# Three-branch gated transformer block with squared-ReLU feed-forward and final normalisation

A Trainium2 kernel in Tile, and a series of changes to it. Each change is traced through the code, then its result is given.

The kernel normalises 1024 tokens, computes two attention branches and one spatial gating branch, gates and merges them, and applies an output projection, a squared-ReLU feed-forward and a final norm. Large products run on TensorE with each fp32 operand split into a high and a low part, three matmuls for each pair, accumulated in PSUM. The output projection and both feed-forward layers use seven block products in place of eight; VectorE forms the block sums in the lines shown, VectorE and GpSimd form the low parts, and ScalarE makes the high parts and the activations. `wp` and `big` hold weight slabs and operands on the right side of SBUF until `bigctx.close()`, after which `pC` takes that memory for five of the `HS` operands. Waits follow from the tiles: a tile takes a slot of its tag at its first write, and the slot comes free when every access to the earlier tile is done.

## The inputs

The reference program's inputs, by name, type and shape:

~~~text
x: float32 [1, 1024, 1024]
attn_norm_g: float32 [1, 1024]
w_in: float32 [1, 1024, 5444]
idx_k_norm_g: float32 [1, 64]
idx_k_norm_b: float32 [1, 64]
sgu_norm_g: float32 [1, 256]
sgu_norm_b: float32 [1, 256]
sgu_w_s: float32 [1, 4, 128, 128]
sgu_b_s: float32 [1, 4, 128]
diff_lambda: float32 [1, 4, 32]
diff_subln_g: float32 [1, 64]
w_branch_a: float32 [1, 256, 1024]
w_branch_b: float32 [1, 256, 1024]
w_branch_c: float32 [1, 256, 1024]
w_out: float32 [1, 1024, 1024]
mlp_norm_g: float32 [1, 1024]
w_ff1: float32 [1, 1024, 4096]
w_ff2: float32 [1, 4096, 1024]
final_norm_g: float32 [1024]
~~~

## The kernel

This version passes the check below. Parts that the changes do not touch are left out, as marked.

~~~python
import math
from contextlib import ExitStack, nullcontext
import concourse.bass as bass
import concourse.tile as tile
from concourse import mybir
from concourse.masks import make_identity
F32 = mybir.dt.float32
F32R = mybir.dt.float32r
BF16 = mybir.dt.bfloat16
F16 = mybir.dt.float16
I32 = mybir.dt.int32
AF = mybir.ActivationFunctionType
ALU = mybir.AluOpType
P = 128
S = 1024
D = 1024
NT = S // P
KC = D // P
D_FF = 4096
TOPK = 256
EPS = 1e-6
NEG = -1e30
LAM_INIT = 0.8 - 0.6 * math.exp(0.0)
INT_MIN = -(2 ** 31)
INT_MAX = 2 ** 31 - 1
GELU_C = math.sqrt(2.0 / math.pi)
O_AQ, O_AK, O_AV, O_IQ, O_IK, O_B, O_CQ, O_CK, O_CV, O_G = (
    0, 256, 512, 768, 1024, 1092, 1604, 1860, 2116, 2372)
IKW = 68
def trunk_kernel(tc, x, attn_g, w_in, ikg, ikb, sgug, sgub, sguw, sgubs, dlam, dsub,
# ... lines 31 to 35 left out
    with ExitStack() as top:
        cst = top.enter_context(tc.tile_pool(name="cst", bufs=1, reuse_waits="tile"))
        bigctx = top.enter_context(ExitStack())
        wp = bigctx.enter_context(tc.tile_pool(name="wp", bufs=1, reuse_waits="tile", side="right"))
        big = bigctx.enter_context(tc.tile_pool(name="big", bufs=4, reuse_waits="tile", side="right"))
        dram = top.enter_context(tc.tile_pool(name="dram", bufs=1, space=bass.MemoryType.DRAM))
        def dma(dst, src):
            nc.sync.dma_start(dst, src)
        spool = [None]
        def small(shape, name, bufs=4, dtype=F32):
            return spool[0].tile(shape, dtype, name=name, tag=name, bufs=bufs)
        def hi(t):
            return t.bitcast(F32)
        def load_slab(pool, src, k0, c0, kc, nb, bufs):
# ... lines 50 to 52 left out
            raw = pool.tile(shape, F32, name="wr", tag="wr" + sz, bufs=br)
            dma(raw, src[k0:k0 + kc * P, c0:c0 + nb].rearrange("(k p) n -> p k n", p=P))
            if bh:
                H = pool.tile(shape, F32R, name="wh", tag="wh" + sz, bufs=bh)
                L = pool.tile(shape, F32R, name="wl", tag="wl" + sz, bufs=bl)
            else:
                HL = pool.tile([P, 2, kc, nb], F32R, name="whl", tag="whl" + sz, bufs=bl)
                H, L = HL[:, 0], HL[:, 1]
# ... lines 61 to 63 left out
        def mm(ps, pairs, gate=None):
            n = len(pairs)
            for i, (st, mv) in enumerate(pairs):
                with tc.issue_after(gate()) if gate else nullcontext():
                    nc.tensor.matmul(ps, st, mv, start=(i == 0), stop=(i == n - 1))
        def split_pairs(chunks):
            pairs = []
            for sh, sl, mh, ml in chunks:
                pairs += [(sh, mh), (sh, ml), (sl, mh)]
            return pairs
        W1 = (2, 3, 3)
        ident = cst.tile([P, P], F32, name="ident")
        make_identity(nc, ident)
        nhalf = cst.tile([P, 8], F32, name="nhalf")
        nc.vector.memset(nhalf, -0.5)
        def rstd_of(ms, shape, name):
            r = small(shape, name)
            nc.gpsimd.tensor_tensor(r, ms, nhalf[:, 0:shape[1]], op=ALU.pow)
            return r
        def rms_apply(xt, gbc, dst, junk):
            ssq = small([P, 1], "ssq")
            nc.scalar.activation(junk, xt, AF.Square, accum_out=ssq)
            ms = small([P, 1], "ms")
            nc.vector.tensor_scalar(ms, ssq, 1.0 / D, EPS, op0=ALU.mult, op1=ALU.add)
            r = rstd_of(ms, [P, 1], "rstd")
            return nc.vector.scalar_tensor_tensor(dst, xt, r, gbc, op0=ALU.mult, op1=ALU.mult)
        def to_T(hn, i, TH, TL, tpool):
            half, c = divmod(i, 4)
            for cg in range(2):
                tp = tpool.tile([P, 4, P], F32, name="tp", tag="tp")
# ... lines 94 to 99 left out
        def big_pair(name):
            Hs = [big.tile([P, 8, 512], F32R, name=name + "H", tag="big") for _ in range(2)]
            Ls = [big.tile([P, 8, 512], F32R, name=name + "L", tag="big") for _ in range(2)]
            return Hs, Ls
        t_g = {z: [dram.tile([P, S], F32, name="t_%s%d" % (z, j)) for j in range(8)] for z in "abc"}
        y_s = {z: [[dram.tile([P, S], F32, name="y_%s%d%d" % (z, l, c)) for c in range(2)] for l in range(2)]
               for z in "abc"}
        wo_s = {n: [dram.tile([2 * P, 512], F32, name="wo_s%d_%d" % (n, kk)) for kk in range(2)] for n in (4, 5, 6, 7)}
        hH, hL = big_pair("h")
        with ExitStack() as ph:
            p1 = ph.enter_context(tc.tile_pool(name="p1", bufs=1, reuse_waits="tile"))
            spool[0] = p1
            pss = ph.enter_context(tc.tile_pool(name="pss", bufs=3, space=bass.MemoryType.PSUM))
            pst = ph.enter_context(tc.tile_pool(name="pst", bufs=2, space=bass.MemoryType.PSUM))
            pso = ph.enter_context(tc.tile_pool(name="pso", bufs=1, space=bass.MemoryType.PSUM))
            psm = ph.enter_context(tc.tile_pool(name="psm", bufs=2, space=bass.MemoryType.PSUM))
            def stk(name, dtype=F32R):
                return p1.tile([P, S], dtype, name=name, tag="stk", bufs=6)
            NE = 4
            def ebuf(name, dtype=F32):
                return p1.tile([P, S], dtype, name=name, tag="E", bufs=NE)
            def eu(name, dtype=F32):
                return p1.tile([P, 1088], dtype, name=name, tag="Eu", bufs=2)
            def ring(tag, bufs, n, dt=F32):
                def f(name, shape=(P, n), dtype=dt):
                    return p1.tile(list(shape), dtype, name=name, tag=tag, bufs=bufs)
                return f
# ... lines 127 to 133 left out
            YW = 2176
            def ybuf(name, dtype=F32R):
                return p1.tile([P, YW], dtype, name=name, tag="y", bufs=2)
            def mmps():
                return psm.tile([P, 512], F32, name="mm", tag="mm")
            def spsum():
                return pss.tile([P, 512], F32, name="S", tag="S")
            def load_cols(c0):
                return [load_slab(wp, w_in, 512 * i, c0, 4, 256, W1) for i in range(2)]
            def load_st(c0):
                return load_slab(wp, w_in, 0, c0, 8, P, W1)
            warm = pt("warm", dtype=BF16)
            nc.vector.memset(warm, 1.0)
            wps = pso.tile([P, 512], F32, name="O", tag="O")
            for _ in range(12):
                nc.tensor.matmul(wps, warm[:, 0:P], warm, start=True, stop=True)
            AHEAD = 2
            xts, normed = [], []
            g_bc = stk("g_bc", F32)
            for i in range(NT):
# ... lines 154 to 156 left out
                if i == 0:
# ... lines 158 to 163 left out
                    for s in range(2):
                        raw = wp.tile([P, 4, 256], F32, name="wr", tag="wr1024", bufs=W1[0])
# ... lines 166 to 183 left out
            def cols(slabs):
                return {k: (slabs[k // 4][0][:, k % 4, :], slabs[k // 4][1][:, k % 4, :]) for k in range(KC)}
            def tok_chunks(i, ws):
                half, c = divmod(i, 4)
                cs = slice(c * P, (c + 1) * P)
                return [(hH[half][:, k, cs], hL[half][:, k, cs]) + ws[k] for k in range(KC)]
            def tr_chunks(half, w, lo=0):
                H, L = w
                return [(H[:, k, :], L[:, k, :], hH[half][:, k, lo:512], hL[half][:, k, lo:512])
                        for k in range(KC)]
            vscr = {"c": dram.tile([4, P, 8, P], F32, name="cvs"), "a": dram.tile([4, P, 8, P], F32, name="avs")}
            def store_v(ps, key, i):
                vt = st2("vt", (P, 4, 2, 64), F32R)
                pv = ps[:, 0:256].rearrange("p (h e) -> p h e", h=4)
                nc.scalar.copy(vt[:, :, 0, :], pv)
                nc.vector.tensor_tensor(vt[:, :, 1, :], pv, hi(vt[:, :, 0, :]), op=ALU.subtract)
                dma(vscr[key].rearrange("h p k e -> p h k e")[:, :, i, :],
                    hi(vt).rearrange("p h l e -> p h (l e)"))
            ikn = sja("ikn", (P, NT, 64), F32)
            wh_sc = p1.tile([P, NT, 4], F32, name="wh_sc")
            mv = p1.tile([P, NT, 2], F32, name="ikmv")
# ... lines 205 to 214 left out
            cm = p1.tile([P, 2 * S], BF16, name="cm")
# ... lines 216 to 222 left out
            sg_bc = p1.tile([P, 256], F32, name="sg_bc")
            sb_bc = p1.tile([P, 256], F32, name="sb_bc")
            dma(sg_bc, sgug[0].partition_broadcast(P))
            dma(sb_bc, sgub[0].partition_broadcast(P))
            subg = p1.tile([P, 1], F32, name="subg")
# ... lines 228 to 232 left out
            neglam = p1.tile([P, 1], F32, name="neglam")
# ... lines 234 to 237 left out
            wT = p1.tile([P, 4, P], F32, name="wsT")
            tp = pst.tile([P, 4, P], F32, name="tp", tag="tp")
# ... lines 240 to 244 left out
            bsT = p1.tile([P, 4], F32, name="bsT")
            tp = pst.tile([P, 4, P], F32, name="tp", tag="tp")
# ... lines 247 to 258 left out
            for g in range(2):
                tp = pst.tile([P, 4, P], F32, name="tp", tag="tp")
# ... lines 261 to 268 left out
            def new_scr(name):
                return [[dram.tile([P, S], F32, name="%s%d%d" % (name, j, l)) for l in range(2)] for j in range(2)]
            def proj_T(c0, scr, lo0=0, gate=None):
                for jt in range(2):
                    w_ = load_st(c0 + jt * P)
                    for half in range(2):
# ... lines 275 to 278 left out
                        H = st2("stH", (P, 512), F32R)
                        L = st2("stL", (P, 512), F32R)
# ... lines 281 to 292 left out
            QT = list(range(2, NT))
# ... lines 294 to 297 left out
            def cmask(i, n):
                return cm[:, S - P * i:S - P * i + n]
            index_mm = []
            def index_head(h):
                j, r = divmod(h, 2)
                Q = stk("iQ")
# ... lines 304 to 328 left out
            M = {}
            NQ = len(QT)
            ON_ACT = (7, 6)
            thr = p1.tile([P, NQ], F32, name="selthr")
            def to_float(K, tag):
                t = small([P, NQ], "selt", 2, I32)
                f = small([P, NQ], tag, 2, I32)
                nc.vector.tensor_scalar(t, K, 31, INT_MAX, op0=ALU.arith_shift_right, op1=ALU.bitwise_and)
                nc.vector.tensor_tensor(f, K, t, op=ALU.bitwise_xor)
                return f
            def sjunk(i):
                return (sja if i in ON_ACT else sjd)("junk")
            def selection():
                for a, i in enumerate(QT):
                    nc.vector.memset(thr[:, a:a + 1], float(P * (i + 1) - TOPK * (2 if i in ON_ACT else 1)))
                K = small([P, NQ], "selK", 1, I32)
# ... lines 345 to 413 left out
            def pv_pair(Pt, j, V, finish):
                O = pso.tile([P, 256], F32, name="O", tag="O")
                last = 2 * j + 1
                for m_ in range(j + 1):
                    blocks = [(kt, q) for kt in (2 * m_, 2 * m_ + 1) for q in range(2) if kt <= 2 * j + q]
                    w = len(blocks) * P
                    tp = pst.tile([P, 4, P], F32, name="tp", tag="tp")
                    order = sorted(range(len(blocks)), key=lambda b: -blocks[b][1])
                    def tr(b):
                        kt, q = blocks[b]
                        return nc.tensor.transpose(tp[:, b, :], Pt[q][:, kt * P:(kt + 1) * P], ident)
# ... lines 425 to 429 left out
                    H = pt("ptH")
                    L = pt("ptL")
# ... lines 432 to 442 left out
            def softmax_tile(logits, n, mask, scale, name):
                E = ebuf(name)
# ... lines 445 to 458 left out
            def c_attention():
                o_s = [dram.tile([P, 4, 256], F32, name="o_s%d" % g) for g in range(2)]
                scale = 32.0 ** -0.5
                for h in range(4):
# ... lines 463 to 472 left out
                    V = stk("cV")
                    dma(hi(V), vscr["c"][h].rearrange("p k e -> p (k e)"))
                    for j in range(4):
# ... lines 476 to 481 left out
                                def logits(a, b, sub=sub, i=i):
                                    ps = spsum()[:, 0:b - a]
                                    nc.tensor.matmul(ps, Qs[sub][:, i * P:(i + 1) * P], Ks[sub][:, a:b],
                                                     start=True, stop=True)
                                    return ps
# ... lines 487 to 500 left out
                        def finish(O, lo, j=j, h=h, r1s=r1s):
                            oT = oa("oT", (64, 256))
                            nc.vector.tensor_tensor(oT, O[0:64, :], lo, op=ALU.add)
                            tp = pst.tile([P, 4, P], F32, name="tp", tag="tp")
# ... lines 505 to 512 left out
                for g in range(2):
                    tps = [pst.tile([P, 4, P], F32, name="tp", tag="tp") for _ in range(2)]
# ... lines 515 to 539 left out
            def sgu():
                def gelu2(ps, dst):
                    sq = g1("gsq")
                    nc.scalar.activation(sq, ps, AF.Square)
                    nc.vector.tensor_scalar(sq, sq, 0.044715, 1.0, op0=ALU.mult, op1=ALU.add)
                    nc.vector.tensor_tensor(sq, sq, ps, op=ALU.mult)
                    nc.scalar.activation(sq, sq, AF.Tanh, scale=GELU_C)
                    nc.vector.scalar_tensor_tensor(dst, sq, 1.0, ps, op0=ALU.add, op1=ALU.mult)
                vs = cols(load_cols(O_B + 256))
                vn_s = [dram.tile([P, 4, 256], F32, name="vn_s%d" % g) for g in range(2)]
# ... lines 550 to 594 left out
            def proj_v(c0, key):
                slabs = cols(load_cols(c0))
                for i in range(NT):
                    ps = mmps()
                    mm(ps[:, 0:256], split_pairs(tok_chunks(i, slabs)))
                    store_v(ps, key, i)
                    yield
            def gate_tile(z, w_, half):
                ps = mmps()
                mm(ps, split_pairs(tr_chunks(half, w_)))
                t = st2("gt")
                nc.scalar.activation(t, ps, AF.Tanh, scale=0.5)
                return t
            def gate_weights(z, j):
                return load_st(O_G + "abc".index(z) * D + j * P)
            EARLY = 4
            def gates(z, n):
                for j in range(n):
                    w_ = gate_weights(z, j)
                    for half in range(2):
                        dma(t_g[z][j][:, half * 512:half * 512 + 512], gate_tile(z, w_, half))
                        yield
            def branch_weights(z, j):
                raw, bH, bL = g1("wr", (P, 2, P)), g1("wh", (P, 2, P), F32R), g1("wl", (P, 2, P), F32R)
                dma(raw, w_br[z][:, j * P:(j + 1) * P].rearrange("(k p) n -> p k n", p=P))
                nc.scalar.copy(bH, raw)
                nc.gpsimd.tensor_tensor(bL, raw, hi(bH), op=ALU.subtract)
                return bH, bL
            def branch_product(t, w_, y, hs):
                (bH, bL), (yH, yL) = w_, y
                ps = mmps()
                mm(ps, split_pairs([(bH[:, k, :], bL[:, k, :], yH[k][:, hs], yL[k][:, hs]) for k in range(2)]))
                nc.vector.scalar_tensor_tensor(t, t, 1.0, ps, op0=ALU.add, op1=ALU.mult)
            def load_y(z, tiles):
                for l in range(2):
                    for c in range(2):
                        dma(hi(tiles[l][c]), y_s[z][l][c])
                return tiles
# ... lines 633 to 659 left out
            def a_attention():
                scale = 64.0 ** -0.5
                for h in range(4):
# ... lines 663 to 671 left out
                    V = stk("aV")
# ... lines 673 to 678 left out
                            def logits(a, b, i=i):
                                ps = spsum()[:, 0:b - a]
                                nc.tensor.matmul(ps, Q[:, i * P:(i + 1) * P], K1[:, a:b], start=True, stop=False)
                                nc.tensor.matmul(ps, Q[:, i * P:(i + 1) * P], K2[:, a:b],
                                                 start=False, stop=True)
                                return ps
# ... lines 685 to 689 left out
                        def finish(O, lo, j=j, rs=rs, jq=jq):
                            yf = oa("yf", (64, 256))
                            yt = [oa("yt", (64, 256), F32R) for _ in range(2)]
                            nc.vector.tensor_tensor(yf, O[0:64, :], lo, op=ALU.add)
                            nc.scalar.copy(yt[0], yf)
                            nc.vector.tensor_tensor(yt[1], yf, hi(yt[0]), op=ALU.subtract)
                            for l in range(2):
                                dma(y_s["a"][l][jq][rs, j * 256:(j + 1) * 256], hi(yt[l]))
                        pv_pair(Pt, j, V, finish)
                        yield
            def chain(*gens):
                for g in gens:
                    yield from g
            done = set()
            def mark(name):
                done.add(name)
                return
                yield
            def zipped(*gens):
                gens = list(gens)
                while gens:
                    for g in list(gens):
                        if next(g, 0) == 0:
                            gens.remove(g)
                        else:
                            yield
            def step(g, n=1):
                for _ in range(n):
                    if next(g, 0) == 0:
                        return False
                return True
            def run_all(g):
                while next(g, 0) is None:
                    pass
            sel = selection()
            PER, count = 2, [0]
            def gate():
                count[0] += 1
                return index_mm[min(count[0] // PER, len(index_mm) - 1)]
# ... lines 729 to 749 left out
            for kk in range(2):
                B = {}
# ... lines 752 to 770 left out
            for raw in raws:
                H, L = [ebuf(nm, F32R).rearrange("p (k n) -> p k n", k=2) for nm in ("waH", "waL")]
# ... lines 773 to 777 left out
            for half in range(2):
                mH[half], mL[half] = [big.tile([P, 8, 512], F32R, name=nm, tag="big") for nm in ("mH", "mL")]
            more = [stk("ta", F32) for _ in range(2)]
            for j in range(8):
                for half in range(2):
# ... lines 783 to 789 left out
                    branch_product(t, wa[j], ya, hs)
                    nc.gpsimd.tensor_tensor(t, t, acc, op=ALU.add)
                    dH = mH[half][:, j, :]
                    nc.scalar.activation(dH, t, AF.Copy, scale=0.5)
                    nc.vector.scalar_tensor_tensor(mL[half][:, j, :], t, 0.5, hi(dH), op0=ALU.mult, op1=ALU.subtract)
        FF_PAIRS = D_FF // (2 * P)
        GROUPS = (4, 4, 4, 4)
        a_s = {n: [dram.tile([P, G, 512], F32, name="a_s%d_%d" % (n, g)) for g, G in enumerate(GROUPS)]
               for n in range(1, 8)}
        pair_at = [(g, i) for g, G in enumerate(GROUPS) for i in range(G)]
        x3_s = [dram.tile([P, D], F32, name="x3_s%d" % i) for i in range(NT)]
        with ExitStack() as ph:
            pC0 = ph.enter_context(tc.tile_pool(name="pC0", bufs=1, reuse_waits="tile"))
            def room(n, name, shape=(P, 2, 4, 512), dtype=F32R):
                return (pC0 if n < 3 else pC).tile(list(shape), dtype, name=name, tag="HS%d" % n)
            ptctx = ph.enter_context(ExitStack())
            pT = ptctx.enter_context(tc.tile_pool(name="pT", bufs=1, reuse_waits="tile"))
            def t8(name):
                return pT.tile([P, 4, 512], F32, name=name, tag="t8", bufs=4)
            def w1_cols(t, kh, e):
                for j in range(2):
                    c0 = (2 * j + e) * P
                    dma(t[:, :, j * P:(j + 1) * P],
                        w_ff1[512 * kh:512 * kh + 512, c0:c0 + P].rearrange("(k p) n -> p k n", p=P))
                return t.rearrange("p k (j n) -> p k j n", j=2)
            pA = ptctx.enter_context(tc.tile_pool(name="pA", bufs=1, reuse_waits="tile"))
            def weight_split(src, i, eng):
                W = pA.tile([P, 2, 4, 2, P], F32R, name="WS", tag="WS%d" % (i % 3))
                nc.scalar.copy(W[:, 0], src)
                eng.tensor_tensor(W[:, 1], src, hi(W[:, 0]), op=ALU.subtract)
                return W[:, 0], W[:, 1]
            def sum_tile(name):
                return pA.tile([P, 4, 2, P], F32, name=name, tag=name)
            x3 = []
            for i in range(3):
                two = pA.tile([P, 2, D], F32, name="x3", tag="WS%d" % i)
                x3 += [two[:, 0], two[:, 1]]
            x3 += [pA.tile([P, D], F32, name="x3", tag=tag) for tag in ("T1", "T2")]
            with ExitStack() as pw:
                p2 = pw.enter_context(tc.tile_pool(name="p2", bufs=1, reuse_waits="tile"))
                spool[0] = p2
                psm = pw.enter_context(tc.tile_pool(name="psm2", bufs=4, space=bass.MemoryType.PSUM))
                def mmps(tag, shape=(P, 512)):
                    return psm.tile(list(shape), F32, name=tag, tag=tag)
                gm = p2.tile([P, D], F32, name="gm")
                for i in range(NT):
                    dma(x3[i], x[i * P:(i + 1) * P, :])
                dma(gm, mlp_g[0].partition_broadcast(P))
                def token_tile(i, hn):
                    half, c = divmod(i, 4)
                    cs = slice(c * P, (c + 1) * P)
                    for cg in range(2):
                        tp = mmps("x", (P, 4, P))
                        for k in range(4):
                            nc.tensor.transpose(tp[:, k, :], hn[:, (4 * cg + k) * P:(4 * cg + k + 1) * P], ident)
                        if half == 0:
                            dH, dL = HS[cg + 1][:, 0, :, cs], HS[cg + 1][:, 1, :, cs]
                            nc.scalar.copy(dH, tp)
                            nc.vector.tensor_tensor(dL, tp, hi(dH), op=ALU.subtract)
                            if cg == 0:
                                nc.gpsimd.tensor_tensor(A11[:, :, cs], hi(dH), hi(dL), op=ALU.add)
                        elif cg == 0:
                            nc.scalar.copy(A21[:, :, cs], tp)
                        else:
                            nc.scalar.copy(A22[:, :, cs], tp)
                            nc.vector.tensor_tensor(S1[:, :, cs], A21[:, :, cs], tp, op=ALU.add)
                ORDER0 = (1, 2, 6, 5, 3, 7, 4)
                X = {n: (mH[half][:, k0:k0 + 4], mL[half][:, k0:k0 + 4])
                     for n, half, k0 in ((1, 0, 0), (2, 0, 4), (4, 1, 4))}
                a21, s1, a11, a12 = t8("a21"), t8("s1"), t8("a11"), t8("a12")
                def whole(dst, half, k0):
                    for a in (0, 2):
                        ks = slice(k0 + a, k0 + a + 2)
                        nc.vector.tensor_tensor(dst[:, a:a + 2], hi(mH[half][:, ks]), hi(mL[half][:, ks]), op=ALU.add)
                def comb(dst, x_, y_, op):
                    for a in (0, 2):
                        nc.vector.tensor_tensor(dst[:, a:a + 2], x_[:, a:a + 2], y_[:, a:a + 2], op=op)
                def parts(n, tile_, src):
                    for a in (0, 2):
                        s_ = slice(a, a + 2)
                        nc.scalar.copy(tile_[:, 0, s_], src[:, s_])
                        nc.vector.tensor_tensor(tile_[:, 1, s_], src[:, s_], hi(tile_[:, 0, s_]), op=ALU.subtract)
                    X[n] = tile_[:, 0], tile_[:, 1]
                def token_sums():
                    whole(a21, 1, 0), whole(s1, 1, 4), comb(s1, a21, s1, ALU.add)
                    whole(a11, 0, 0), comb(a21, a11, a21, ALU.subtract), comb(a11, s1, a11, ALU.subtract)
                    parts(6, room(1, "S2w"), a11)
                    parts(5, room(2, "S1w"), s1)
                    yield
                    whole(a12, 0, 4), comb(a12, a12, a11, ALU.subtract)
                    yield
                    parts(3, big.tile([P, 2, 4, 512], F32R, name="S4w", tag="big"), a12)
                    parts(7, big.tile([P, 2, 4, 512], F32R, name="S3w", tag="big"), a21)
                    yield
                def wo_slab(n, kk):
                    if n in wo_s:
                        return load_slab(wp, wo_s[n][kk], 0, 0, 2, 512, W1)
                    kh, e = {1: (0, 0), 2: (1, 0), 3: (1, 1)}[n]
                    return load_slab(wp, w_out, 512 * kh + 256 * kk, 512 * e, 2, 512, W1)
                pieces = [(n, kk) for n in ORDER0 for kk in range(2)]
                slabs = [wo_slab(*pieces[i]) for i in range(2)]
                sums = token_sums()
                next(sums)
                b0, b2 = [None] * 4, [None] * 4
                HS = {}
                for at, (n, kk) in enumerate(pieces):
                    if at + 2 < len(pieces):
                        slabs.append(wo_slab(*pieces[at + 2]))
                    if at in (1, 4):
                        next(sums)
                    if at == 8:
                        HS.update({n_: room(n_, "HS%d" % n_) for n_ in (1, 2)})
                        early = pT.tile([P, 2, 4, 256], F32, name="early", tag="t8", bufs=4)
                        B11, B12 = w1_cols(early[:, 0], 0, 0), w1_cols(early[:, 1], 0, 1)
                        A11, S1, A21, A22 = [t8(nm) for nm in ("A11", "S1", "A21", "A22")]
                    if at == 13:
                        def wr():
                            return wp.tile([P, 4, 256], F32, name="wr", tag="wr1024", bufs=W1[0])
                        B21 = w1_cols(wr(), 1, 0)
                        T1 = wr().rearrange("p k (j n) -> p k j n", j=2)
                        nc.vector.tensor_tensor(T1, B12, B11, op=ALU.subtract)
                        WS = [weight_split(B11, 0, nc.gpsimd), weight_split(B21, 1, nc.gpsimd)]
                    wH, wL = slabs[at]
                    for c in range(4):
                        if kk == 0 and n == 1:
                            b0[c] = mmps("b0")
                        elif kk == 0 and n in (2, 5):
                            b2[c] = mmps("x")
                        ps = b2[c] if n in (2, 5, 3) else b0[c]
                        cs = slice(c * P, (c + 1) * P)
                        xH, xL = X[n]
                        prs = split_pairs([(xH[:, 2 * kk + k, cs], xL[:, 2 * kk + k, cs], wH[:, k, :], wL[:, k, :])
                                           for k in range(2)])
                        for m_, (st_, mv_) in enumerate(prs):
                            nc.tensor.matmul(ps, st_, mv_, start=(kk == 0 and n in (1, 2, 5) and m_ == 0),
                                             stop=(kk == 1 and m_ == len(prs) - 1), skip_group_check=True)
                        if kk == 0:
                            continue
                        t_, d_ = {1: (0, 0), 2: (0, 0), 6: (0, 1), 3: (0, 1), 5: (1, 1), 7: (1, 1), 4: (1, 0)}[n]
                        i = 4 * t_ + c
                        xs = x3[i][:, d_ * 512:(d_ + 1) * 512]
                        nc.vector.tensor_tensor(xs, xs, ps, op=ALU.add)
                        if n in (3, 4):
                            dma(x3_s[i], x3[i])
                            hn = p2.tile([P, D], F32, name="hn", tag="hn", bufs=2)
                            rms_apply(x3[i], gm, hn, hn)
                            token_tile(i, hn)
            pB = None
            ORDER2 = (1, 2, 6, 5, 7, 3, 4)
            G = GROUPS[0]
            def own(name, shape, dtype=F32):
                return pB.tile([P] + shape, dtype, name=name, tag=name)
            def split_tile(side, i):
                if i % 3 == 2:
                    return own("%sS2" % side, [2, G, 512], F32R)
                return room({"a0": 5, "w0": 7, "a1": 4, "w1": 3}["%s%d" % (side, i % 3)], side + "S")
            araws = {}
            def araw(i):
                if i % 3 == 2:
                    return own("araw2", [G, 512])
                if i % 3 == 0:
                    both = room(6, "araw", (P, 2, G, 512), F32)
                    araws[i], araws[i + 1] = both[:, 0], both[:, 1]
                return araws.pop(i)
            def operands():
                at = 0
                for g in range(len(GROUPS)):
                    B = {}
                    for e in range(2):
                        R = room(1 + e, "w2raw", (P, G, 1024), F32)
                        src = w_ff2[g * G * 2 * P:(g + 1) * G * 2 * P, :].rearrange("(g e p) n -> e p g n", e=2, p=P)
                        dma(R, src[e])
                        for d_ in range(2):
                            B[e, d_] = R[:, :, d_ * 512:(d_ + 1) * 512]
                        yield
                    for n in ORDER2:
                        if n == 6:
                            T1, T2 = own("T1b", [G, 512]), own("T2b", [G, 512])
                        raw = araw(at)
                        dma(raw, a_s[n][g])
                        if n == 6:
                            nc.vector.tensor_tensor(T1, B[0, 1], B[0, 0], op=ALU.subtract)
                            nc.vector.tensor_tensor(T2, B[1, 1], T1, op=ALU.subtract)
                        elif n == 7:
                            nc.vector.tensor_tensor(B[0, 1], B[1, 1], B[0, 1], op=ALU.subtract)
                        elif n == 4:
                            nc.vector.tensor_tensor(B[1, 0], B[1, 0], T2, op=ALU.subtract)
                        src = {1: B[0, 0], 2: B[1, 0], 6: T2 if n == 6 else None, 5: T1 if n == 5 else None,
                               7: B[0, 1], 3: B[1, 1], 4: B[1, 0]}[n]
                        both = []
                        for t, s_, eng in ((split_tile("a", at), raw, nc.vector),
                                           (split_tile("w", at), src, nc.gpsimd)):
                            for i in range(G):
                                nc.scalar.copy(t[:, 0, i], s_[:, i])
                                eng.tensor_tensor(t[:, 1, i], s_[:, i], hi(t[:, 0, i]), op=ALU.subtract)
                            both.append(t)
                        at += 1
                        yield g, n, both
            ops2 = operands()
            ready = []
            with ExitStack() as pa:
                psA = pa.enter_context(tc.tile_pool(name="psA", bufs=8, space=bass.MemoryType.PSUM))
                def bank():
                    return psA.tile([P, 512], F32, name="ff", tag="ff")
                WS.append(weight_split(T1, 2, nc.vector))
                bigctx.close()
                pA2 = pa.enter_context(tc.tile_pool(name="pA2", bufs=1, reuse_waits="tile"))
                pC = ph.enter_context(tc.tile_pool(name="pC", bufs=1, reuse_waits="tile", side="right"))
                for n in (4, 3, 5, 7, 6):
                    HS[n] = room(n, "HS%d" % n)
                def half_op(eng, dst, x_, y_, op):
                    for a in (0, 2):
                        eng.tensor_tensor(dst[:, a:a + 2], x_[:, a:a + 2], y_[:, a:a + 2], op=op)
                def split(dst, src):
                    for a in (0, 2):
                        s_ = slice(a, a + 2)
                        nc.scalar.copy(dst[:, 0, s_], src[:, s_])
                        nc.vector.tensor_tensor(dst[:, 1, s_], src[:, s_], hi(dst[:, 0, s_]), op=ALU.subtract)
                def token_side():
                    for c in range(4):
                        cs = slice(c * P, (c + 1) * P)
                        nc.scalar.copy(HS[5][:, 0, :, cs], S1[:, :, cs])
                        nc.vector.tensor_tensor(HS[5][:, 1, :, cs], S1[:, :, cs], hi(HS[5][:, 0, :, cs]),
                                                op=ALU.subtract)
                    yield
                    half_op(nc.vector, S1, S1, A11, ALU.subtract)
                    split(HS[6], S1)
                    yield
                    half_op(nc.vector, A11, A11, A21, ALU.subtract)
                    split(HS[7], A11)
                    yield
                    split(HS[4], A22)
                    yield
                    half_op(nc.vector, A21, hi(HS[2][:, 0]), hi(HS[2][:, 1]), ALU.add)
                    half_op(nc.vector, A21, A21, S1, ALU.subtract)
                    split(HS[3], A21)
                    yield
                ORDER = (1, 2, 5, 6, 7, 4, 3)
                def load_w1(dp):
                    B = {}
                    for kh in range(2):
                        raw = pA2.tile([P, 4, 512], F32, name="wraw", tag="wraw", bufs=2)
                        dma(raw, w_ff1[512 * kh:512 * kh + 512, dp * 512:dp * 512 + 512]
                            .rearrange("(k p) n -> p k n", p=P))
                        rv = raw.rearrange("p k (j e n) -> p k j e n", j=2, e=2)
                        for e in range(2):
                            B[kh, e] = rv[:, :, :, e, :]
                    return B
                def weight_side(dp):
                    B = load_w1(dp)
                    i = 7 * dp
                    eng = nc.gpsimd if dp else nc.vector
                    if dp == 0:
                        yield from WS
                    else:
                        yield weight_split(B[0, 0], i, eng)
                        yield weight_split(B[1, 0], i + 1, eng)
                    t1 = sum_tile("T1")
                    nc.vector.tensor_tensor(t1, B[0, 1], B[0, 0], op=ALU.subtract)
                    if dp:
                        yield weight_split(t1, i + 2, eng)
                    t2 = sum_tile("T2")
                    nc.vector.tensor_tensor(t2, B[1, 1], t1, op=ALU.subtract)
                    yield weight_split(t2, i + 3, eng)
                    nc.vector.tensor_tensor(B[0, 1], B[1, 1], B[0, 1], op=ALU.subtract)
                    yield weight_split(B[0, 1], i + 4, eng)
                    nc.vector.tensor_tensor(B[1, 0], B[1, 0], t2, op=ALU.subtract)
                    yield weight_split(B[1, 0], i + 5, eng)
                    yield weight_split(B[1, 1], i + 6, eng)
                def ev(name):
                    return pA2.tile([P, 512], F32, name=name, tag="ev", bufs=5)
                def stream():
                    for dp in range(FF_PAIRS // 2):
                        for n, W in zip(ORDER, weight_side(dp)):
                            yield dp, n, W
                ws = stream()
                queue = [next(ws), next(ws)]
                tok = token_side()
                next(tok)
                st = [None, None]
                for step_ in range(7 * FF_PAIRS // 2):
                    nxt = next(ws, None)
                    if nxt is not None:
                        queue.append(nxt)
                    next(tok, None)
                    dp, n, W = queue.pop(0)
                    for j in range(2):
                        if n == 1:
                            st[j] = dict(b0=bank(), b2=None)
                        q = st[j]
                        if n == 5:
                            q["b2"] = bank()
                        ps = bank() if n == 2 else q["b2"] if n in (5, 3) else q["b0"]
                        prs = split_pairs([(W[0][:, k, j, :], W[1][:, k, j, :],
                                            HS[n][:, 0, k, :], HS[n][:, 1, k, :]) for k in range(4)])
                        for m_, (s_, mv_) in enumerate(prs):
                            nc.tensor.matmul(ps, s_, mv_, start=(n in (1, 5, 2) and m_ == 0), stop=(m_ == len(prs) - 1),
                                             skip_group_check=True)
                        def square(c):
                            nc.scalar.activation(c, c, AF.Relu)
                            nc.scalar.activation(c, c, AF.Square)
                        if n in (1, 6, 7):
                            t = ev("u")
                            nc.scalar.copy(t, ps)
                            q[n] = t
                        if n == 2:
                            a4 = q["a4"] = pT.tile([P, 4, 512], F32, name="a4", tag="t8", bufs=4)
                            nc.vector.tensor_tensor(a4[:, 0, :], q[1], ps, op=ALU.add)
                            square(a4[:, 0, :])
                        elif n == 7:
                            nc.vector.tensor_tensor(q["a4"][:, 3, :], q[7], q["b2"], op=ALU.add)
                            square(q["a4"][:, 3, :])
                        elif n == 4:
# ... lines 1103 to 1106 left out
                            s4 = q["s4"] = pT.tile([P, 4, 512], F32, name="s4", tag="t8", bufs=4)
                            nc.vector.tensor_tensor(s4[:, 0, :], a21, a22, op=ALU.add)
                            nc.vector.tensor_tensor(s4[:, 1, :], s4[:, 0, :], a11, op=ALU.subtract)
                            nc.vector.tensor_tensor(s4[:, 2, :], a11, a21, op=ALU.subtract)
                            for n_, src in ((1, a11), (4, a22), (5, s4[:, 0, :]), (6, s4[:, 1, :]), (7, s4[:, 2, :])):
                                dma(a_s[n_][pair_at[2 * dp + j][0]][:, pair_at[2 * dp + j][1], :], src)
                        elif n == 3:
                            a12, s4 = q["a4"][:, 1, :], q["s4"]
                            nc.vector.tensor_tensor(a12, q[6], ps, op=ALU.add)
                            square(a12)
                            nc.vector.tensor_tensor(s4[:, 3, :], a12, s4[:, 1, :], op=ALU.subtract)
                            for n_, src in ((2, a12), (3, s4[:, 3, :])):
                                dma(a_s[n_][pair_at[2 * dp + j][0]][:, pair_at[2 * dp + j][1], :], src)
                    if dp == FF_PAIRS // 2 - 1 and n in (1, 2, 7):
                        ready.append(next(ops2))
            ready = ready[2:]
            ptctx.close()
            pB = ph.enter_context(tc.tile_pool(name="pB", bufs=1, reuse_waits="tile"))
            spool[0] = pB
            psB = ph.enter_context(tc.tile_pool(name="psB", bufs=8, space=bass.MemoryType.PSUM))
            x3 = [pB.tile([P, D], F32, name="x3b_%d" % i) for i in range(NT)]
            gm = pB.tile([P, D], F32, name="gmb")
            last_junk = pB.tile([P, 512], BF16, name="last_junk")
            def next_ops():
                r = next(ops2, 0)
                while r is None:
                    r = next(ops2, 0)
                return r
            half_ms = {}
            def final_half(i, d_):
                xs, gs = x3[i][:, d_ * 512:d_ * 512 + 512], gm[:, d_ * 512:d_ * 512 + 512]
                ssq = small([P, 1], "fsq%d" % d_, NT)
                nc.scalar.activation(last_junk, xs, AF.Square, accum_out=ssq)
                if i not in half_ms:
                    ms = half_ms[i] = small([P, 1], "fms", NT)
                    nc.vector.tensor_scalar(ms, ssq, 1.0 / D, EPS, op0=ALU.mult, op1=ALU.add)
                    nc.gpsimd.tensor_tensor(xs, xs, gs, op=ALU.mult)
                    return
                ms = small([P, 1], "ms")
                nc.vector.scalar_tensor_tensor(ms, ssq, 1.0 / D, half_ms[i], op0=ALU.mult, op1=ALU.add)
                r = rstd_of(ms, [P, 1], "rstd")
                o_ = (1 - d_) * 512
                nc.scalar.activation(x3[i][:, o_:o_ + 512], x3[i][:, o_:o_ + 512], AF.Copy, scale=r)
                nc.vector.scalar_tensor_tensor(xs, xs, r, gs, op0=ALU.mult, op1=ALU.mult)
                dma(out[i * P:(i + 1) * P, :], x3[i])
            ready.append(next_ops())
            b0, b2 = [None] * 4, [None] * 4
            while ready:
# ... lines 1155 to 1164 left out
                for c in range(4):
                    if n in (1, 2, 5):
                        ps = psB.tile([P, 512], F32, name="fo", tag="fo")
# ... lines 1168 to 1186 left out
_INS = ["x", "attn_norm_g", "w_in", "idx_k_norm_g", "idx_k_norm_b", "sgu_norm_g", "sgu_norm_b", "sgu_w_s",
        "sgu_b_s", "diff_lambda", "diff_subln_g", "w_branch_a", "w_branch_b", "w_branch_c", "w_out",
        "mlp_norm_g", "w_ff1", "w_ff2", "final_norm_g"]
_OUTS = [((1, S, D), "float32")]
def kernel(**inputs):
# ... lines 1192 to 1198 left out
    for name in _INS:
        a = _np.ascontiguousarray(inputs[name])
        arrays[f"in_{name}_dram"] = a
        args.append(nc.dram_tensor(f"in_{name}_dram", a.shape, _mybir.dt.from_np(a.dtype), kind="ExternalInput").ap())
    for i, (shape, dtype) in enumerate(_OUTS):
        dt = _mybir.dt.from_np(_np.dtype(dtype))
        args.append(nc.dram_tensor(f"out_{i}_dram", shape, dt, kind="ExternalOutput").ap())
# ... lines 1206 to 1210 left out
~~~

## The check

Each version is built for the chip and then run in the instruction-level simulator with its race detector on. The run must end, and the outputs must be finite and agree with the reference within bounds. A version can fail by a data race (a PSUM bank conflict among them), a semaphore race, a deadlock, NaN or inf, wrong values, a read of memory that it has not written, or a refusal by the build. The simulator fills memory that was never written with NaN and refuses most reads of bytes that still belong to an earlier tile. Tile gives a tile its slot at its first write; tiles of one tag take their slots in the order in which the code first writes them, while other ready work may be reordered; a deadlock over slots is found when the kernel is built.

## Change 1, to the kernel above

~~~diff
--- before.py
+++ after.py
@@ -1040,13 +1040,13 @@
                     i = 7 * dp
                     eng = nc.gpsimd if dp else nc.vector
                     if dp == 0:
+                        t1 = T1
                         yield from WS
                     else:
                         yield weight_split(B[0, 0], i, eng)
                         yield weight_split(B[1, 0], i + 1, eng)
-                    t1 = sum_tile("T1")
-                    nc.vector.tensor_tensor(t1, B[0, 1], B[0, 0], op=ALU.subtract)
-                    if dp:
+                        t1 = sum_tile("T1")
+                        nc.vector.tensor_tensor(t1, B[0, 1], B[0, 0], op=ALU.subtract)
                         yield weight_split(t1, i + 2, eng)
                     t2 = sum_tile("T2")
                     nc.vector.tensor_tensor(t2, B[1, 1], t1, op=ALU.subtract)
~~~

For the first column group, weight_side now takes t1 from the existing T1 tile in wp rather than computing the difference again into sum_tile("T1"). Two things are to be checked: whether T1 keeps its bytes until t2 has read them although bigctx.close() passes wp's memory to pC, and whether T1, built from B12 and B11, equals B[0, 1] minus B[0, 0] in value and layout.

`T1 = wr().rearrange(...)` is the last `wr1024` tile that the code requests, because the final `wo_slab` is loaded at `at == 11`. Nothing in `wp` takes its slot afterwards. Its readers are `weight_split(T1, 2, nc.vector)` and now the subtraction into `t2`, and a `pC` tile over those bytes waits for both. That subtraction needs `B[1, 1]` from `wraw` in `pA2`, and the slot of tag `T2`, which `x3[7]` leaves after its store and `rms_apply`. None of these needs a tile of `pC`, so `t2` is computed first and `T1` keeps its bytes until then.

`w1_cols` copies columns `(2 * j + e) * P` of rows 0 to 511: `B11` starts at columns 0 and 256, `B12` at 128 and 384. `load_w1(0)` takes columns 0 to 511, and its `(j e n)` view steps 256 for `j` and 128 for `e`, so the same columns stand at the same `[k, j, n]`. Both differences are fp32 on VectorE, and no line rewrites `T1`. `t2` receives the same numbers.

Verdict: it passes the check.

Result: the version passed the check.

## Change 2, on top of change 1

~~~diff
--- before.py
+++ after.py
@@ -812,25 +812,13 @@
                     dma(t[:, :, j * P:(j + 1) * P],
                         w_ff1[512 * kh:512 * kh + 512, c0:c0 + P].rearrange("(k p) n -> p k n", p=P))
                 return t.rearrange("p k (j n) -> p k j n", j=2)
-            pA = ptctx.enter_context(tc.tile_pool(name="pA", bufs=1, reuse_waits="tile"))
-            def weight_split(src, i, eng):
-                W = pA.tile([P, 2, 4, 2, P], F32R, name="WS", tag="WS%d" % (i % 3))
-                nc.scalar.copy(W[:, 0], src)
-                eng.tensor_tensor(W[:, 1], src, hi(W[:, 0]), op=ALU.subtract)
-                return W[:, 0], W[:, 1]
-            def sum_tile(name):
-                return pA.tile([P, 4, 2, P], F32, name=name, tag=name)
-            x3 = []
-            for i in range(3):
-                two = pA.tile([P, 2, D], F32, name="x3", tag="WS%d" % i)
-                x3 += [two[:, 0], two[:, 1]]
-            x3 += [pA.tile([P, D], F32, name="x3", tag=tag) for tag in ("T1", "T2")]
             with ExitStack() as pw:
                 p2 = pw.enter_context(tc.tile_pool(name="p2", bufs=1, reuse_waits="tile"))
                 spool[0] = p2
                 psm = pw.enter_context(tc.tile_pool(name="psm2", bufs=4, space=bass.MemoryType.PSUM))
                 def mmps(tag, shape=(P, 512)):
                     return psm.tile(list(shape), F32, name=tag, tag=tag)
+                x3 = [p2.tile([P, D], F32, name="x3_%d" % i) for i in range(NT)]
                 gm = p2.tile([P, D], F32, name="gm")
                 for i in range(NT):
                     dma(x3[i], x[i * P:(i + 1) * P, :])
@@ -903,12 +891,7 @@
                         B11, B12 = w1_cols(early[:, 0], 0, 0), w1_cols(early[:, 1], 0, 1)
                         A11, S1, A21, A22 = [t8(nm) for nm in ("A11", "S1", "A21", "A22")]
                     if at == 13:
-                        def wr():
-                            return wp.tile([P, 4, 256], F32, name="wr", tag="wr1024", bufs=W1[0])
-                        B21 = w1_cols(wr(), 1, 0)
-                        T1 = wr().rearrange("p k (j n) -> p k j n", j=2)
-                        nc.vector.tensor_tensor(T1, B12, B11, op=ALU.subtract)
-                        WS = [weight_split(B11, 0, nc.gpsimd), weight_split(B21, 1, nc.gpsimd)]
+                        B21 = w1_cols(wp.tile([P, 4, 256], F32, name="wr", tag="wr1024", bufs=W1[0]), 1, 0)
                     wH, wL = slabs[at]
                     for c in range(4):
                         if kk == 0 and n == 1:
@@ -988,9 +971,23 @@
             ops2 = operands()
             ready = []
             with ExitStack() as pa:
+                pA = pa.enter_context(tc.tile_pool(name="pA", bufs=1, reuse_waits="tile"))
                 psA = pa.enter_context(tc.tile_pool(name="psA", bufs=8, space=bass.MemoryType.PSUM))
                 def bank():
                     return psA.tile([P, 512], F32, name="ff", tag="ff")
+                def weight_split(src, i, eng):
+                    W = pA.tile([P, 2, 4, 2, P], F32R, name="WS", tag="WS%d" % (i % 3))
+                    nc.scalar.copy(W[:, 0], src)
+                    eng.tensor_tensor(W[:, 1], src, hi(W[:, 0]), op=ALU.subtract)
+                    return W
+                def sum_tile(name):
+                    return pA.tile([P, 4, 2, P], F32, name=name, tag=name)
+                T1 = sum_tile("T1")
+                WS = [weight_split(B11, 0, nc.gpsimd)]
+                pA.tile([P, 2, 4, 2, P], F32R, name="WS", tag="WS1")
+                nc.vector.tensor_tensor(T1, B12, B11, op=ALU.subtract)
+                WS.append(weight_split(B21, 1, nc.vector))
+                sum_tile("T2")
                 WS.append(weight_split(T1, 2, nc.vector))
                 bigctx.close()
                 pA2 = pa.enter_context(tc.tile_pool(name="pA2", bufs=1, reuse_waits="tile"))
@@ -1080,7 +1077,7 @@
                         if n == 5:
                             q["b2"] = bank()
                         ps = bank() if n == 2 else q["b2"] if n in (5, 3) else q["b0"]
-                        prs = split_pairs([(W[0][:, k, j, :], W[1][:, k, j, :],
+                        prs = split_pairs([(W[:, 0, k, j, :], W[:, 1, k, j, :],
                                             HS[n][:, 0, k, :], HS[n][:, 1, k, :]) for k in range(4)])
                         for m_, (s_, mv_) in enumerate(prs):
                             nc.tensor.matmul(ps, s_, mv_, start=(n in (1, 5, 2) and m_ == 0), stop=(m_ == len(prs) - 1),
~~~

The change opens pA only after p2 has closed, moves x3 into p2, and builds T1 and all of WS there. Two things are to be checked: whether the reads of early into T1 and WS0 can run without waiting for anything that needs S1's t8 slot, and whether the WS1 and T2 tiles requested but never written leave those tags a usable slot for later tiles.

Tag `t8` has four slots. `early`, `A11`, `A21` and `A22` are first written before `S1`, so `S1` needs the slot that `early` leaves. `early` is read by the subtraction into `T1` and by `weight_split(B11, 0, nc.gpsimd)`. Their targets lie in `pA`, whose 32 KB stand where `p2` had more than 44 KB, so they wait only for tiles of `p2`. There `x3[i]` ends with its store and `rms_apply`, and `hn` with its transposes. For token tiles 4 to 7 the `cg == 0` banks leave after the copy into `A21`. Three `cg == 1` banks stay for `S1`, and the fourth `x` bank serves the last two `tp` tiles in turn. All transposes run with `S1` unwritten, `p2` drains, and `early` is read.

The `WS1` tile bound to no variable and the one from `sum_tile("T2")` there are never written. A slot is given at the first write, so they hold none. The single `WS1` slot goes to the split of `B21`, and that of `T2` to `t2`. `W[:, 0, k, j, :]` addresses the part that `W[0][:, k, j, :]` did.

Verdict: it passes the check.

Result: the version passed the check.

## Change 3, to the kernel above

~~~diff
--- before.py
+++ after.py
@@ -903,12 +903,17 @@
                         B11, B12 = w1_cols(early[:, 0], 0, 0), w1_cols(early[:, 1], 0, 1)
                         A11, S1, A21, A22 = [t8(nm) for nm in ("A11", "S1", "A21", "A22")]
                     if at == 13:
-                        def wr():
-                            return wp.tile([P, 4, 256], F32, name="wr", tag="wr1024", bufs=W1[0])
-                        B21 = w1_cols(wr(), 1, 0)
-                        T1 = wr().rearrange("p k (j n) -> p k j n", j=2)
+                        def wp_tile(kind, dtype, at_):
+                            return wp.tile([P, 4, 256], dtype, name="w" + kind, tag="w%s1024" % kind, bufs=W1[at_])
+                        B21 = w1_cols(wp_tile("r", F32, 0), 1, 0)
+                        T1 = wp_tile("r", F32, 0).rearrange("p k (j n) -> p k j n", j=2)
                         nc.vector.tensor_tensor(T1, B12, B11, op=ALU.subtract)
-                        WS = [weight_split(B11, 0, nc.gpsimd), weight_split(B21, 1, nc.gpsimd)]
+                        WS = []
+                        for src, eng in ((B11, nc.gpsimd), (B21, nc.gpsimd), (T1, nc.vector)):
+                            W = [wp_tile(kind, F32R, 1).rearrange("p k (j n) -> p k j n", j=2) for kind in "hl"]
+                            nc.scalar.copy(W[0], src)
+                            eng.tensor_tensor(W[1], src, hi(W[0]), op=ALU.subtract)
+                            WS.append(W)
                     wH, wL = slabs[at]
                     for c in range(4):
                         if kk == 0 and n == 1:
~~~

The change builds splits of B11, B21 and T1 during the last output piece, in wp's wh1024 and wl1024 slots instead of pA. Two things are to be checked: whether WS, as weight_side(0) yields it, pairs each n of ORDER with its own weight split, and whether the splits stay in wp until their matmuls have read them although pC takes that memory after bigctx.close().

The new loop puts the splits of `B11`, `B21` and `T1` into `WS`, and `WS.append(weight_split(T1, 2, nc.vector))` still adds a fourth entry. `zip(ORDER, weight_side(dp))` then gives n = 1, 2 and 5 their own splits, but n = 6 the split of `T1` again, and n = 7, 4 and 3 each the split before theirs. That makes wrong sums, but only in a run, and the build comes first.

`pC` holds five tiles of 16 KB, 80 of the 96 KB that `wp` (32) and `big` (64) leave, `wp`'s bytes included. The first write of `HS[5]` waits there for the splits in `wp` to be released. The third split is released by the matmuls of n = 5, and those read `HS[5]`: a circle.

With `HS[5]` unwritten, `S1` cannot be overwritten, so `A11` and `A21` stay; `A22` waits for `HS[4]`, also in `pC`. All four `t8` slots stay taken and `a4` of `n == 2` gets none. The product of n = 6 never runs, keeps `WS2`, and the split of `B[1, 0]` waits behind it.

Verdict: it deadlocks.

Result: the version deadlocked.

~~~text
DeadlockException: Deadlock detected!
Tile w2raw_11259 (needed by I-11260, InstDMACopy from kernel.py::43) is waiting for a slot of tag 'HS1' of pool 'pC0' (bufs=1); all of that tag's slots are held by HS1_8932.
Tile w2raw_11300 (needed by I-11301, InstDMACopy from kernel.py::43) is waiting for a slot of tag 'HS2' of pool 'pC0' (bufs=1); all of that tag's slots are held by HS2_8933.
Tile WS_9505 (needed by I-9506, InstTensorCopy from kernel.py::818) is waiting for a slot of tag 'WS2' of pool 'pA' (bufs=1); all of that tag's slots are held by WS_9323.
Tile a4_9406 (needed by I-9407, InstTensorTensor from kernel.py::1102) is waiting for a slot of tag 't8' of pool 'pT' (bufs=4); all of that tag's slots are held by A11_8939, A21_8941, A22_8942, S1_8940.
[cut]
~~~

## Change 4, on top of change 2

~~~diff
--- before.py
+++ after.py
@@ -1042,8 +1042,9 @@
                     else:
                         yield weight_split(B[0, 0], i, eng)
                         yield weight_split(B[1, 0], i + 1, eng)
-                        t1 = sum_tile("T1")
-                        nc.vector.tensor_tensor(t1, B[0, 1], B[0, 0], op=ALU.subtract)
+                    t1 = sum_tile("T1")
+                    nc.vector.tensor_tensor(t1, B[0, 1], B[0, 0], op=ALU.subtract)
+                    if dp:
                         yield weight_split(t1, i + 2, eng)
                     t2 = sum_tile("T2")
                     nc.vector.tensor_tensor(t2, B[1, 1], t1, op=ALU.subtract)
~~~

The change makes weight_side compute t1 into a new sum_tile("T1") for every column group, the first included, instead of reusing T1 there. Two things are to be checked: whether T1's last reader, weight_split(T1, 2, nc.vector), can finish before the new tile needs the single slot of tag T1, and whether t1 reads B[0, 1] before weight_side overwrites it in place.

In the version it starts from, `T1` was read by `weight_split(T1, 2, nc.vector)` and by `t2`; now the split is its only reader. The split writes tag `WS2`, where no earlier tile holds the slot, over bytes that `p2` has left. Those come free once the stores, `rms_apply` and transposes of `p2`'s tiles are done, none of which reads a tile of `weight_side`. Nor does the split read `wraw` or any `HS` tile. It therefore completes by itself, and the one slot of tag `T1` passes to the new tile, whose only reader in the first group is the subtraction into `t2`.

`t1` reads `B[0, 1]` and `B[0, 0]`, views of the `wraw` tile for `kh == 0`. The in-place line `nc.vector.tensor_tensor(B[0, 1], B[1, 1], B[0, 1], op=ALU.subtract)` stands after the reads for `t1`, so the write is ordered behind them, and `B[0, 0]` is never written again. `if dp:` keeps the extra yield out of the first group: three entries of `WS` and four later splits make seven, in `ORDER`.

Verdict: it passes the check.

Result: the version passed the check.

## Change 5, to the kernel above

~~~diff
--- before.py
+++ after.py
@@ -812,6 +812,9 @@
                     dma(t[:, :, j * P:(j + 1) * P],
                         w_ff1[512 * kh:512 * kh + 512, c0:c0 + P].rearrange("(k p) n -> p k n", p=P))
                 return t.rearrange("p k (j n) -> p k j n", j=2)
+            psm = ptctx.enter_context(tc.tile_pool(name="psm2", bufs=4, reuse_waits="tile", space=bass.MemoryType.PSUM))
+            def mmps(tag, shape=(P, 512)):
+                return psm.tile(list(shape), F32, name=tag, tag=tag)
             pA = ptctx.enter_context(tc.tile_pool(name="pA", bufs=1, reuse_waits="tile"))
             def weight_split(src, i, eng):
                 W = pA.tile([P, 2, 4, 2, P], F32R, name="WS", tag="WS%d" % (i % 3))
@@ -828,9 +831,6 @@
             with ExitStack() as pw:
                 p2 = pw.enter_context(tc.tile_pool(name="p2", bufs=1, reuse_waits="tile"))
                 spool[0] = p2
-                psm = pw.enter_context(tc.tile_pool(name="psm2", bufs=4, space=bass.MemoryType.PSUM))
-                def mmps(tag, shape=(P, 512)):
-                    return psm.tile(list(shape), F32, name=tag, tag=tag)
                 gm = p2.tile([P, D], F32, name="gm")
                 for i in range(NT):
                     dma(x3[i], x[i * P:(i + 1) * P, :])
@@ -853,6 +853,12 @@
                         else:
                             nc.scalar.copy(A22[:, :, cs], tp)
                             nc.vector.tensor_tensor(S1[:, :, cs], A21[:, :, cs], tp, op=ALU.add)
+                def block_product(n, W, j, ps):
+                    prs = split_pairs([(W[0][:, k, j, :], W[1][:, k, j, :], HS[n][:, 0, k, :], HS[n][:, 1, k, :])
+                                       for k in range(4)])
+                    for m_, (s_, mv_) in enumerate(prs):
+                        nc.tensor.matmul(ps, s_, mv_, start=(n in (1, 5, 2) and m_ == 0), stop=(m_ == len(prs) - 1),
+                                         skip_group_check=True)
                 ORDER0 = (1, 2, 6, 5, 3, 7, 4)
                 X = {n: (mH[half][:, k0:k0 + 4], mL[half][:, k0:k0 + 4])
                      for n, half, k0 in ((1, 0, 0), (2, 0, 4), (4, 1, 4))}
@@ -891,7 +897,7 @@
                 sums = token_sums()
                 next(sums)
                 b0, b2 = [None] * 4, [None] * 4
-                HS = {}
+                HS, hns = {}, []
                 for at, (n, kk) in enumerate(pieces):
                     if at + 2 < len(pieces):
                         slabs.append(wo_slab(*pieces[at + 2]))
@@ -913,15 +919,15 @@
                     for c in range(4):
                         if kk == 0 and n == 1:
                             b0[c] = mmps("b0")
-                        elif kk == 0 and n in (2, 5):
+                        elif kk == 0 and n in (2, 4, 5):
                             b2[c] = mmps("x")
-                        ps = b2[c] if n in (2, 5, 3) else b0[c]
+                        ps = b2[c] if n in (2, 4, 5, 3) else b0[c]
                         cs = slice(c * P, (c + 1) * P)
                         xH, xL = X[n]
                         prs = split_pairs([(xH[:, 2 * kk + k, cs], xL[:, 2 * kk + k, cs], wH[:, k, :], wL[:, k, :])
                                            for k in range(2)])
                         for m_, (st_, mv_) in enumerate(prs):
-                            nc.tensor.matmul(ps, st_, mv_, start=(kk == 0 and n in (1, 2, 5) and m_ == 0),
+                            nc.tensor.matmul(ps, st_, mv_, start=(kk == 0 and n in (1, 2, 4, 5) and m_ == 0),
                                              stop=(kk == 1 and m_ == len(prs) - 1), skip_group_check=True)
                         if kk == 0:
                             continue
@@ -933,7 +939,17 @@
                             dma(x3_s[i], x3[i])
                             hn = p2.tile([P, D], F32, name="hn", tag="hn", bufs=2)
                             rms_apply(x3[i], gm, hn, hn)
-                            token_tile(i, hn)
+                            if n == 3:
+                                token_tile(i, hn)
+                            else:
+                                hns.append(hn)
+                                if c >= 2:
+                                    token_tile(i - 2, hns[c - 2])
+                first = []
+                for j in range(2):
+                    first.append(mmps("b0"))
+                    block_product(1, WS[0], j, first[j])
+                    token_tile(6 + j, hns[2 + j])
             pB = None
             ORDER2 = (1, 2, 6, 5, 7, 3, 4)
             G = GROUPS[0]
@@ -988,9 +1004,6 @@
             ops2 = operands()
             ready = []
             with ExitStack() as pa:
-                psA = pa.enter_context(tc.tile_pool(name="psA", bufs=8, space=bass.MemoryType.PSUM))
-                def bank():
-                    return psA.tile([P, 512], F32, name="ff", tag="ff")
                 WS.append(weight_split(T1, 2, nc.vector))
                 bigctx.close()
                 pA2 = pa.enter_context(tc.tile_pool(name="pA2", bufs=1, reuse_waits="tile"))
@@ -1075,16 +1088,13 @@
                     dp, n, W = queue.pop(0)
                     for j in range(2):
                         if n == 1:
-                            st[j] = dict(b0=bank(), b2=None)
+                            st[j] = dict(b0=first[j] if dp == 0 else mmps("b0"), b2=None)
                         q = st[j]
                         if n == 5:
-                            q["b2"] = bank()
-                        ps = bank() if n == 2 else q["b2"] if n in (5, 3) else q["b0"]
-                        prs = split_pairs([(W[0][:, k, j, :], W[1][:, k, j, :],
-                                            HS[n][:, 0, k, :], HS[n][:, 1, k, :]) for k in range(4)])
-                        for m_, (s_, mv_) in enumerate(prs):
-                            nc.tensor.matmul(ps, s_, mv_, start=(n in (1, 5, 2) and m_ == 0), stop=(m_ == len(prs) - 1),
-                                             skip_group_check=True)
+                            q["b2"] = mmps("x")
+                        ps = mmps("x") if n == 2 else q["b2"] if n in (5, 3) else q["b0"]
+                        if n > 1 or dp:
+                            block_product(n, W, j, ps)
                         def square(c):
                             nc.scalar.activation(c, c, AF.Relu)
                             nc.scalar.activation(c, c, AF.Square)
@@ -1123,7 +1133,7 @@
             ptctx.close()
             pB = ph.enter_context(tc.tile_pool(name="pB", bufs=1, reuse_waits="tile"))
             spool[0] = pB
-            psB = ph.enter_context(tc.tile_pool(name="psB", bufs=8, space=bass.MemoryType.PSUM))
+            psB = ph.enter_context(tc.tile_pool(name="psB", bufs=8, reuse_waits="tile", space=bass.MemoryType.PSUM))
             x3 = [pB.tile([P, D], F32, name="x3b_%d" % i) for i in range(NT)]
             gm = pB.tile([P, D], F32, name="gmb")
             last_junk = pB.tile([P, 512], BF16, name="last_junk")
~~~

The change shares psm2 across both phases, gives output product 4 its own x bank, delays some token_tile calls, and issues the first feed-forward product early. Two things are to be checked: whether x3's (1, 0) block receives every product that its sum needs, including those accumulated in b0, and whether each new b0 or x tile gets a bank whose earlier readers do not wait on it.

Before the diff, `b0[c]` is started by n = 1 and then takes n = 6, 7 and 4 with `start` false. The Trainium skill, "PSUM — Partial Sum Buffer", says that a matmul without `first_mm` adds where the bit is set. At n = 4 the bank so holds products 1, 6, 7 and 4, and `nc.vector.tensor_tensor(xs, xs, ps, op=ALU.add)` adds all four into block (1, 0). The diff gives n = 4 a new `x` bank and sets `start`, so `ps` holds product 4 alone. The earlier adds from `b0` went to (0, 0), (0, 1) and (1, 1). Block (1, 0), rows 512 to 1023 and columns 0 to 511, thus loses products 1, 6 and 7, and `x3_s` and `rms_apply` carry that on.

Each tag has four banks. The four `x` tiles of n = 4 leave by their own adds. `b0[c]` is last read at n = 7, so `first[j]` finds banks. n = 2 and n = 5 take two `x` banks each, and the evacuation of n = 2 waits for a `t8` slot, which by then comes free without a further `x` bank. The run ends, with wrong output in those rows.

Verdict: it gives wrong values.

Result: the version gave wrong values.

~~~text
output 0 (1, 1024, 1024): relative error 6.555e-01 (under 2e-2 is asked for); farthest at (0, 826, 452): -15.888660430908203 for 11.636517524719238
~~~

## Change 6, on top of change 2

~~~diff
--- before.py
+++ after.py
@@ -891,7 +891,17 @@
                         B11, B12 = w1_cols(early[:, 0], 0, 0), w1_cols(early[:, 1], 0, 1)
                         A11, S1, A21, A22 = [t8(nm) for nm in ("A11", "S1", "A21", "A22")]
                     if at == 13:
-                        B21 = w1_cols(wp.tile([P, 4, 256], F32, name="wr", tag="wr1024", bufs=W1[0]), 1, 0)
+                        def wp_tile(kind, dtype, at_):
+                            return wp.tile([P, 4, 256], dtype, name="w" + kind, tag="w%s1024" % kind, bufs=W1[at_])
+                        B21 = w1_cols(wp_tile("r", F32, 0), 1, 0)
+                        T1 = wp_tile("r", F32, 0).rearrange("p k (j n) -> p k j n", j=2)
+                        nc.vector.tensor_tensor(T1, B12, B11, op=ALU.subtract)
+                        WS = []
+                        for src, eng in ((B11, nc.gpsimd), (B21, nc.gpsimd), (T1, nc.vector)):
+                            W = [wp_tile(kind, F32R, 1).rearrange("p k (j n) -> p k j n", j=2) for kind in "hl"]
+                            nc.scalar.copy(W[0], src)
+                            eng.tensor_tensor(W[1], src, hi(W[0]), op=ALU.subtract)
+                            WS.append(W)
                     wH, wL = slabs[at]
                     for c in range(4):
                         if kk == 0 and n == 1:
@@ -979,16 +989,9 @@
                     W = pA.tile([P, 2, 4, 2, P], F32R, name="WS", tag="WS%d" % (i % 3))
                     nc.scalar.copy(W[:, 0], src)
                     eng.tensor_tensor(W[:, 1], src, hi(W[:, 0]), op=ALU.subtract)
-                    return W
+                    return W[:, 0], W[:, 1]
                 def sum_tile(name):
                     return pA.tile([P, 4, 2, P], F32, name=name, tag=name)
-                T1 = sum_tile("T1")
-                WS = [weight_split(B11, 0, nc.gpsimd)]
-                pA.tile([P, 2, 4, 2, P], F32R, name="WS", tag="WS1")
-                nc.vector.tensor_tensor(T1, B12, B11, op=ALU.subtract)
-                WS.append(weight_split(B21, 1, nc.vector))
-                sum_tile("T2")
-                WS.append(weight_split(T1, 2, nc.vector))
                 bigctx.close()
                 pA2 = pa.enter_context(tc.tile_pool(name="pA2", bufs=1, reuse_waits="tile"))
                 pC = ph.enter_context(tc.tile_pool(name="pC", bufs=1, reuse_waits="tile", side="right"))
@@ -1077,7 +1080,7 @@
                         if n == 5:
                             q["b2"] = bank()
                         ps = bank() if n == 2 else q["b2"] if n in (5, 3) else q["b0"]
-                        prs = split_pairs([(W[:, 0, k, j, :], W[:, 1, k, j, :],
+                        prs = split_pairs([(W[0][:, k, j, :], W[1][:, k, j, :],
                                             HS[n][:, 0, k, :], HS[n][:, 1, k, :]) for k in range(4)])
                         for m_, (s_, mv_) in enumerate(prs):
                             nc.tensor.matmul(ps, s_, mv_, start=(n in (1, 5, 2) and m_ == 0), stop=(m_ == len(prs) - 1),
~~~

The change computes T1 and the first three weight splits during the last output piece, in wp slots, and drops their construction in pA. Two things are to be checked: whether no HS tile that pC places over the wh1024 and wl1024 slots is needed by the matmuls that still read WS there, and whether the third split's slots come free without waiting on that split.

`wp` has 2 + 3 + 3 slots of 4 KB, 32 KB, and `big` has 64 KB. After `bigctx.close()` the five `HS` tiles of `pC`, 16 KB each, take 80 of these 96 KB, `wp`'s slots included. `WS` is now read there by the matmuls of n = 1, 2 and 5. The first two read `HS[1]` and `HS[2]`, which lie in `pC0`. Those of n = 5 read `HS[5]`, a tile of `pC`. Its first write waits for the splits in `wp` to be released, and the third split is released only by the matmuls of n = 5.

The third split takes the slots of slab 13, which end with the matmuls of the last piece. Those read `X[4]` and the slab and no entry of `WS`, so this place holds.

The circle stops `token_side`. `S1` waits to be read into `HS[5]`, `A11` and `A21` wait behind `S1`, and `A22` waits for `HS[4]` in `pC`. The four `t8` slots stay held, `a4` of `n == 2` gets none, and the build cannot order the rest.

Verdict: it deadlocks.

Result: the version deadlocked.

~~~text
DeadlockException: Deadlock detected!
Tile w2raw_11260 (needed by I-11261, InstDMACopy from kernel.py::43) is waiting for a slot of tag 'HS1' of pool 'pC0' (bufs=1); all of that tag's slots are held by HS1_8932.
Tile w2raw_11301 (needed by I-11302, InstDMACopy from kernel.py::43) is waiting for a slot of tag 'HS2' of pool 'pC0' (bufs=1); all of that tag's slots are held by HS2_8933.
Tile a4_9411 (needed by I-9412, InstTensorTensor from kernel.py::1097) is waiting for a slot of tag 't8' of pool 'pT' (bufs=4); all of that tag's slots are held by A11_8939, A21_8941, A22_8942, S1_8940.
Tile WS_9506 (needed by I-9507, InstTensorCopy from kernel.py::990) is waiting for a slot of tag 'WS0' of pool 'pA' (bufs=1); all of that tag's slots are held by WS_9389.
[cut]
~~~
